# A change to a kernel

A Trainium2 kernel in raw Bass. Each change is traced through the code before it is run; then its result is given, and at the end why.

## The inputs

From the reference program:

~~~python
D_MODEL = 1024
BATCH = 1
SEQ = 256
DEPTH = 2
CTX_LEN = 256
GRID_W = 64
HEAD_DIM = 64
ROPE_THETA = 10000.0
EPS = 1e-6
NEG_INF = -1e30
D_FF = 2816
N_BRANCH = 4
BRANCH_W = 256
WA_Q_HEADS = 4
WA_KV_HEADS = 2
WA_WINDOW = 128
WA_BLOCK = 128
NA_HEADS = 4
NA_ROWS = 8
NA_COLS = 16
NA_QCOLS = 16
NA_KCOLS = 32
GA_Q_HEADS = 4
GA_KV_HEADS = 2
GA_BLOCK = 128
SSM_HEADS = 4
SSM_HEAD_DIM = 64
SSM_GROUPS = 2
SSM_STATE = 128
SSM_CONV = 5
SSM_CHUNK = 128
SSM_INNER = SSM_HEADS * SSM_HEAD_DIM
SSM_CONV_CH = SSM_INNER + 2 * SSM_GROUPS * SSM_STATE
IN_SIZES = (WA_Q_HEADS * HEAD_DIM, WA_KV_HEADS * HEAD_DIM, WA_KV_HEADS * HEAD_DIM,
            NA_HEADS * HEAD_DIM, NA_HEADS * HEAD_DIM, NA_HEADS * HEAD_DIM,
            GA_Q_HEADS * HEAD_DIM, GA_KV_HEADS * HEAD_DIM, GA_KV_HEADS * HEAD_DIM,
            SSM_INNER, SSM_CONV_CH, 2 * SSM_HEADS,
            N_BRANCH * D_MODEL)
kernel_name = 'hybrid_flow_backbone'
~~~

The reference program's inputs, by name, type and shape:

~~~text
x: float32 [1, 256, 1024]
c: float32 [1, 1024]
ctx: float32 [1, 256, 1024]
c_ctx: float32 [1024]
w_mod: float32 [2, 1024, 9216]
b_mod: float32 [2, 9216]
norm_ffn1: float32 [2, 1024]
ffn1_w_gate: float32 [2, 1024, 2816]
ffn1_w_up: float32 [2, 1024, 2816]
ffn1_w_down: float32 [2, 2816, 1024]
norm_mix: float32 [2, 1024]
w_in: float32 [2, 1024, 6920]
b_gate: float32 [2, 4096]
attn_sink: float32 [2, 4]
na_rpb: float32 [2, 4, 15, 31]
qk_norm_q: float32 [2, 64]
qk_norm_k: float32 [2, 64]
ssm_conv_w: float32 [2, 5, 768]
ssm_conv_b: float32 [2, 768]
ssm_dt_bias: float32 [2, 2, 4]
ssm_a_log: float32 [2, 2, 4]
ssm_d: float32 [2, 4]
ssm_norm: float32 [2, 256]
w_branch: float32 [2, 4, 256, 1024]
w_out: float32 [2, 1024, 1024]
norm_ffn2: float32 [2, 1024]
ffn2_w_gate: float32 [2, 1024, 2816]
ffn2_w_up: float32 [2, 1024, 2816]
ffn2_w_down: float32 [2, 2816, 1024]
final_norm: float32 [1024]
~~~

## The kernel

This version passes the check below. Parts that the changes do not touch are left out, as marked.

~~~python
from contextlib import ExitStack
import numpy as np
import concourse.bass as bass
from concourse import mybir
F32 = mybir.dt.float32
F32R = mybir.dt.float32r
ALU = mybir.AluOpType
ACT = mybir.ActivationFunctionType
AX_X = mybir.AxisListType.X
P = 128
LAYERS = 2
D = 1024
DC = D // P
LAT, CTX = 256, 256
TOK = LAT + CTX
FF = 2816
HD = 64
EPS = 1e-6
NEG = -1e30
BIG = 8.0
SCALE = HD ** -0.5
GRID_W, NA_ROWS, NA_COLS = 64, 8, 16
ROWS = LAT // GRID_W
CONV = 5
DT_COL = 2816
GATE_COL = DT_COL + 8
MOD_CHUNKS = 9 * DC
AQ, AK, AV, BQ, BK, BV, CQ, CK, CV, Z, XS, SB_, SC_ = 0, 2, 3, 4, 6, 8, 10, 12, 13, 14, 16, 18, 20
IN_CHUNKS = 22
QCHUNKS = [AQ, AQ + 1, BQ, BQ + 1, CQ, CQ + 1, Z, Z + 1]
KCHUNKS = [c for c in range(IN_CHUNKS) if c not in QCHUNKS]
VCHUNKS = [AV, BV, BV + 1, CV]
NORMED = [CQ, CQ + 1, CK]
ROTATED = [CQ, CQ + 1, CK, AQ, AQ + 1, AK]
SWAPPED = [AK, CK]
IN_ORDER = [XS, XS + 1, SB_, SB_ + 1, SC_, SC_ + 1, CQ, CQ + 1, CK, AQ, AQ + 1, AK, AV, BV, BV + 1, CV,
            Z, Z + 1, BQ, BQ + 1, BK, BK + 1]
PREP = {0: [("conv", 0)], 1: [("conv", 1)], 2: [("conv", 2)], 3: [("conv", 3)], 4: [("conv", 4)], 5: [("conv", 5)],
# ... lines 39 to 42 left out
V_BMOD, V_NORM, V_BGATE = 0, 72, 96
V_CONVW, V_CONVB, V_SNORM, V_QG, V_KG, V_FIN = 0, 30, 36, 38, 39, 40
PACK2 = 48
CONST_COLS = {}
# ... lines 47 to 52 left out
CONSTS = _at
FIRST_CONSTS = CONST_COLS["ones"][1]
def constants():
    c = np.zeros((P, CONSTS), np.float32)
    def put(name, a):
        lo, hi = CONST_COLS[name]
        c[:a.shape[0], lo:hi] = a
# ... lines 60 to 78 left out
    put("wmask", np.concatenate([np.where(np.abs(t * P + p - k) <= 128, 0.0, NEG) for t in range(2)], 1).astype(np.float32))
    qc, kc = p % GRID_W, k % GRID_W
    start = np.clip(qc - NA_COLS // 2, 0, GRID_W - NA_COLS)
    ok = (kc >= start) & (kc < start + NA_COLS)
    put("nvalid", np.where(ok, BIG, 0.0).astype(np.float32))
    put("nneg", np.where(ok, 0.0, NEG).astype(np.float32))
    pos = np.arange(LAT)
    axes = np.stack([pos // GRID_W, pos % GRID_W], 0).astype(np.float32)
    inv = (np.float32(1.0) / (np.float32(10000.0) ** (np.arange(HD // 4, dtype=np.float32) * np.float32(4.0) / np.float32(HD)))).astype(np.float32)
    ang = np.zeros((P, LAT), np.float32)
# ... lines 89 to 97 left out
class Signal:
    def __init__(self, nc, ctx, name, values, by=1):
        self.sem = ctx.enter_context(nc.semaphore(name))
        self.name, self.values, self.by, self.count = name, values, by, 0
    def done(self, ins, step=None):
        ins.then_inc(self.sem, self.by)
        self.count += self.by
        self.values[self.name, step] = self.count
    def mark(self, step):
        self.values[self.name, step] = self.count
    def wait(self, eng, step):
        eng.wait_ge(self.sem, self.values.get((self.name, step), self.by))
class Unit:
    def __init__(self, kind, rows, dmas):
        self.kind, self.rows, self.dmas = kind, rows, dmas
SLOTS = 4
SLOT_ROWS = 10
PARTS = [(0, 8), (8, 8), (16, 6)]
MOD_FIRST = 16
MOD_AT = {(0, 1, 0): (0, 16, 1), (0, 1, 1): (0, 32, 1), (0, 1, 2): (0, 48, 2),
          (0, 2, 0): (1, 0, 1), (0, 2, 1): (1, 16, 1), (0, 2, 2): (1, 32, 1),
          (1, 1, 0): (1, 44, 1), (1, 1, 2): (1, 60, 1)}
PORTIONS = {(0, "in"): (0, 2 * DC, (0,), ()), (0, "gate"): (2 * DC, 3 * DC, (), (0,)), (0, "rest"): (3 * DC, 9 * DC, (1, 2), (1, 2)),
# ... lines 121 to 123 left out
    def stage(name, n, kind, rows, dmas=1):
        first[name] = len(units)
        units.extend(Unit(kind, rows, dmas) for _ in range(n))
# ... lines 127 to 149 left out
def build(nc, values, x, c, ctx_tokens, c_ctx, w_mod, b_mod, norm_ffn1, ffn1_w_gate, ffn1_w_up, ffn1_w_down,
          norm_mix, w_in, b_gate, attn_sink, na_rpb, qk_norm_q, qk_norm_k, ssm_conv_w, ssm_conv_b, ssm_dt_bias,
          ssm_a_log, ssm_d, ssm_norm, w_branch, w_out, norm_ffn2, ffn2_w_gate, ffn2_w_up, ffn2_w_down, final_norm,
          consts, out):
# ... lines 154 to 156 left out
    with ExitStack() as ctx:
        def sb(name, shape, dt=F32, where=ctx):
            return where.enter_context(nc.sbuf_tensor(name, shape, dt))
        def signal(name, by=1):
            return Signal(nc, ctx, name, values, by)
        X = sb("X", [P, DC, TOK])
# ... lines 163 to 167 left out
        cst = sb("cst", [P, CONSTS])
# ... lines 169 to 203 left out
        with ExitStack() as region:
            Q = sb("Q", [P, 8, TOK], F32, region)
            with ExitStack() as mixer:
                K = sb("K", [P, 14, TOK], F32, mixer)
# ... lines 208 to 219 left out
        bias_rows = nc.dram_tensor("bias_rows", (LAYERS, 4, 2 * ROWS - 1, GRID_W, P), F32, kind="Internal").ap()
        mod_rows = nc.dram_tensor("mod_rows", (LAYERS, 2, 4, MOD_CHUNKS * P), F32, kind="Internal").ap()
        bank = [ctx.enter_context(nc.psum_tensor(f"bank{b}", [P, TOK], F32)) for b in range(8)]
        def const(name):
            lo, hi = CONST_COLS[name]
            return cst[:, lo:hi]
        def chunk(c):
            return Q[:, QCHUNKS.index(c)] if c in QCHUNKS else K[:, KCHUNKS.index(c)]
        loaded = [ctx.enter_context(nc.semaphore(f"loaded{s}")) for s in range(SLOTS)]
        unit_done = ctx.enter_context(nc.semaphore("unit_done"))
        hi_made = ctx.enter_context(nc.semaphore("hi_made"))
        lo_made = ctx.enter_context(nc.semaphore("lo_made"))
        silu_done = ctx.enter_context(nc.semaphore("silu_done"))
        inner_made = ctx.enter_context(nc.semaphore("inner_made"))
        inner_hi_made = ctx.enter_context(nc.semaphore("inner_hi_made"))
        inner_lo_made = ctx.enter_context(nc.semaphore("inner_lo_made"))
        added = ctx.enter_context(nc.semaphore("added"))
        gate_done = ctx.enter_context(nc.semaphore("gate_done"))
        gated = ctx.enter_context(nc.semaphore("gated"))
        branch_added = ctx.enter_context(nc.semaphore("branch_added"))
        mod_copied = ctx.enter_context(nc.semaphore("mod_copied"))
        mod_stored = ctx.enter_context(nc.semaphore("mod_stored"))
        mod_loads = signal("mod_loads", 16)
        mod_turned = signal("mod_turned")
        start_loads = signal("start_loads", 16)
        const_loads = signal("const_loads", 16)
        cond_loads = signal("cond_loads", 16)
        pack_loads = signal("pack_loads", 16)
        layer_loads = signal("layer_loads", 16)
        bias_loads = signal("bias_loads", 16)
        rows_written = signal("rows_written", 16)
        out_stored = signal("out_stored", 16)
        pe_start = signal("pe_start")
# ... lines 253 to 255 left out
        squares = signal("squares")
# ... lines 257 to 265 left out
        prep_done = signal("prep_done")
# ... lines 267 to 304 left out
        def attention_tasks(last_layer):
            return [(br, h, st, qt) for br in range(3) for h in range(4) for st in range(1 if last_layer else 2) for qt in range(2)]
        SOURCES = (2, 3, 0, 1)
        def first_part(last_layer, t):
            per = 1 if last_layer else 2
            return t // per if t % per == 0 else None
        def second_part(last_layer, t):
            per = 1 if last_layer else 2
            return t // per if t % per == per - 1 else None
        def spread_head(slot):
            return slot // 5 if slot is not None and slot % 5 == 0 and slot < 20 else None
        def source_step(slot):
            if slot is None or slot < 0 or slot >= 20 or slot % 5 == 0:
                return None
            h, i = slot // 5, slot % 5 - 1
            return 4 * h + i, h, SOURCES[i]
        def behind(slot, lag):
            return None if slot is None else slot - lag
        def value_column(br, h):
            return (h // 2 * HD, P + h * HD, 3 * P + h // 2 * HD)[br]
        def dve_link(dve, ins):
            dve_chain.done(ins, dve_chain.count)
            dve.wait_ge(dve_chain.sem, dve_chain.count)
        def act_link(act, ins):
            act_chain.done(ins, act_chain.count)
            act.wait_ge(act_chain.sem, act_chain.count)
        block = ctx.enter_context(nc.Block())
        def tokens(l, name):
            return LAT if l == LAYERS - 1 and name in ("q", "merge", "ffn2") else TOK
        def in_tokens(l, c):
            return tokens(l, "q") if c in QCHUNKS or c >= SC_ else TOK
        def streams(n):
            return range(n // LAT)
# ... lines 338 to 350 left out
        COND_AT = 256 + 2 * PACK2
        def start_chunks(i):
            return range(2 * i, 2 * i + 2)
        TURN_AT = 5
        def next_norm(l, name):
            if name == (1, 2):
                return (l, "mix"), TOK
            if name == "out":
                return (l, 2), tokens(l, "ffn2")
            if name == (2, 2):
                return ((l + 1, 1), TOK) if l + 1 < LAYERS else (("final", 0), LAT)
            return None, 0
        n_roots = {next_norm(l, name)[0]: 3 * l + i for l in range(LAYERS) for i, name in enumerate([(1, 2), "out", (2, 2)])}
        def next_modulation(l, name, d):
            if (l, name, d) == (0, (1, 0), 0):
                return [(0, "gate")]
            if name == (1, 2) and d == TURN_AT:
                return [(l, "rest")]
            return [(l + 1, "in")] if name == (2, 2) and d == TURN_AT and l + 1 < LAYERS else []
        @block.sync
        def _(sp):
            def columns(w, l, col, rows=None, row0=0):
                v = w[l].rearrange("(c p) n -> p c n", p=P)
                if rows is not None:
                    v = v[:, row0:row0 + rows, :]
                return v[:, :, bass.ds(col, P)]
            def load(u, i, per, *sources):
                unit = units[u]
                if u >= SLOTS or not isinstance(i, int):
                    old = units[u - SLOTS + per[0]]
                    if old.kind == "mod":
                        sp.wait_ge(unit_done, u - SLOTS + 1 + i * per[0])
                    else:
                        sp.wait_ge(lo_made, old.product - per[1] + 1 + i * per[1])
                for rows, src in sources:
                    sp.dma_start(raw[unit.slot][:, rows[0]:rows[1], :], src).then_inc(loaded[unit.slot], 16)
            def stage(u0, n, source):
                for j in range(SLOTS):
                    load(u0 + j, 0, (0, 0), *source(j))
                turns = (n - SLOTS) // SLOTS
                if turns > 0:
                    with sp.Fori(1, turns + 1) as i:
                        for j in range(SLOTS):
                            load(u0 + j, i, (SLOTS, SLOTS), *source(i * SLOTS + j))
                for j in range(SLOTS * (turns + 1), n):
                    load(u0 + j, 0, (0, 0), *source(j))
            cond_loads.done(sp.dma_start(cond_in[0:DC, :], c.rearrange("a (r c) -> (a r) c", c=P)))
            cond_loads.done(sp.dma_start(cond_in[DC:2 * DC, :], c_ctx.rearrange("(r c) -> r c", c=P)), "all")
            for l in range(LAYERS):
                if l == 0:
                    stage(first["mod"], MOD_FIRST, lambda j: [((0, DC), columns(w_mod, 0, j * P))])
                for ffn in (1, 2):
                    wg, wu, wd = ffn_weights[ffn]
                    if ffn == 2:
# ... lines 405 to 407 left out
                        def merge_unit(k, d, i):
                            load(u0 + k, i, (SLOTS, SLOTS) if not isinstance(i, int) else (0, 0),
                                 ((0, DC), columns(w_in, l, GATE_COL + k * D + d * P)),
                                 ((DC, DC + 2), w_branch[l, k].rearrange("(c p) n -> p c n", p=P)[:, :, bass.ds(d * P, P)]))
                        for k in range(4):
                            merge_unit(k, 0, 0)
# ... lines 414 to 422 left out
                        def turn_loads(i, per):
                            for j in range(4):
                                for q in range(ahead):
                                    load(u0 + step * j + q, i, per, ((0, DC), columns(
                                        w_mod, extra[0], i * (4 * ahead * P) + (extra[1] + ahead * j + q) * P)))
                                load(u0 + step * j + step - 1, i, per,
                                     ((0, DC), columns((wg, wu)[j % 2], l, i * (2 * P) + (c0 + j // 2) * P)))
# ... lines 430 to 437 left out
        def split_hi(act, n, i=0, per=(0, 0)):
            if n >= len(product_units):
                return
            unit = units[product_units[n]]
            act.wait_ge(loaded[unit.slot], unit.loaded + i * (16 * unit.dmas * per[0] // SLOTS))
            if n >= 2:
                act.wait_ge(unit_done, product_units[n - 2] + 1 + i * per[0])
            act.activation(w_hi[n % 2][:, 0:unit.rows, :], raw[unit.slot][:, 0:unit.rows, :], ACT.Copy).then_inc(hi_made, 1)
        def split_lo(dve, n, i=0, per=(0, 0)):
            if n >= len(product_units):
                return
            unit = units[product_units[n]]
            dve.wait_ge(hi_made, n + 1 + i * per[1])
            dve.tensor_tensor(w_lo[n % 2][:, 0:unit.rows, :], raw[unit.slot][:, 0:unit.rows, :],
                              w_hi[n % 2][:, 0:unit.rows, :].bitcast(F32), ALU.subtract).then_inc(lo_made, 1)
        def turns(eng, n_turns, body):
            body(0)
            if n_turns > 2:
                with eng.Fori(1, n_turns - 1) as i:
                    body(i)
            if n_turns > 1:
                body(n_turns - 1)
        def at(u0, j, i, step=1):
            j = step * j + step - 1
            return (u0 + 4 * step * i + j, 0, (0, 0)) if isinstance(i, int) else (u0 + j, i, (4 * step, 4))
        def step_of(l, ffn, part):
            return 1 + MOD_AT[l, ffn, part][2] if (l, ffn, part) in MOD_AT else 1
# ... lines 465 to 470 left out
        portion_fours = {(0, "in"): MOD_FIRST // 4, (0, "gate"): mod_first[0, 1, 1], (0, "rest"): mod_first[0, 2, 0],
                         (1, "in"): mod_first[1, 1, 0], (1, "rest"): mod_first["end"]}
        @block.tensor
        def _(pe):
            def product(u, i, per, psum, rows, rhs, before=None, row0=0, signal_it=True):
# ... lines 476 to 487 left out
            def first_pair(a, b, n, key, between=None):
                for u, i, per in (a, b):
                    pe.wait_ge(lo_made, units[u].product + 1 + i * per[1])
                for step in range(DC + 2):
                    for which, ((u, _, _), k) in enumerate(((a, step), (b, step - 2))):
                        if not 0 <= k < DC:
                            continue
                        if which == 0:
                            h_made.wait(pe, (*key, k))
                        s = units[u].product % 2
                        psum, hi, lo = bank[which][:, 0:n], h_hi[:, k, 0:n], h_lo[:, k, 0:n]
                        pe.matmul(psum, w_hi[s][:, k, :], hi, start=(k == 0), stop=False)
                        pe.matmul(psum, w_hi[s][:, k, :], lo, start=False, stop=False)
                        mm = pe.matmul(psum, w_lo[s][:, k, :], hi, start=False, stop=(k == DC - 1))
                        if k == DC - 1:
                            mm.then_inc(unit_done, 1)
                            if which == 0 and between:
                                between()
            def h_rhs(n):
                return lambda k: (h_hi[:, k, 0:n], h_lo[:, k, 0:n])
            def sum_square(key, n, k):
                squares.wait(pe, (key, k))
                mm = pe.matmul(bank[6][:, 0:n], const("ones"), wa[:, k % 2, 0:n], start=(k == 0), stop=(k == DC - 1))
                sums.done(mm, (key, k))
            def modulation(u, i, per, j, m):
                unit = units[u]
                pe.wait_ge(loaded[unit.slot], unit.loaded + i * (16 * per[0] // SLOTS))
                if j == 0 and m is not None:
                    pe.wait_ge(mod_copied, m)
                for k in range(DC):
                    rows = slice(32 * (k % 4), 32 * (k % 4) + 32)
                    mm = pe.matmul(bank[7][rows, j * P:(j + 1) * P], cact[:, k, :], raw[unit.slot][:, k, :],
                                   start=(k < 4), stop=(k >= 4))
                mm.then_inc(unit_done, 1)
            def turn_modulation(l, portion):
                mod_loads.wait(pe, (l, portion))
                r0, r1, _, _ = PORTIONS[l, portion]
                n = r1 - r0
                pe.wait_ge(mod_copied, portion_fours[l, portion])
                for s in range(2):
                    for j in range(4):
                        mm = pe.matmul(bank[7][:, s * MOD_CHUNKS + r0:s * MOD_CHUNKS + r1], scores_flat[0:n, (4 * s + j) * P:(4 * s + j + 1) * P],
                                       const("ident")[0:n, 0:n], start=(j == 0), stop=(j == 3))
                mod_turned.done(mm, (l, portion))
# ... lines 532 to 559 left out
            def between(l, name, d):
                key, n = next_norm(l, name)
                if key and d > 0:
                    sum_square(key, n, d - 1)
                for args in next_modulation(l, name, d):
                    turn_modulation(*args)
                if key and d == DC - 1:
                    sum_square(key, n, d)
            def down(l, ffn, part, n):
                u0, a0 = first["down", l, ffn, part], add_first[l, (ffn, part)]
                rows = PARTS[part][1]
                last = inner_first[l, ffn, part] + rows
                for d in range(DC):
                    if a0 + d >= 2:
                        pe.wait_ge(added, a0 + d - 1)
                    product(u0 + d, 0, (0, 0), bank[4 + d % 2][:, 0:n], rows, lambda k: (inner_hi[:, k, 0:n], inner_lo[:, k, 0:n]),
                            (lambda k: pe.wait_ge(inner_lo_made, last - rows + k + 1)) if d == 0 else None)
                    between(l, (ffn, part), d)
            def prepare(l, step, i):
# ... lines 579 to 625 left out
                elif step == "cum":
                    prepared.wait(pe, (l, "tok", 0))
                    act_prepared.wait(pe, (l, "swap", 0))
                    for st in range(2):
                        n_mm = 0
                        for j in range(2):
                            for src, tri in ((tokf, "trif"), (tokb, "trib")):
                                strip = const(tri)[:, P - j * P:P - j * P + LAT]
                                mm = pe.matmul(bank[5][0:8, st * LAT:(st + 1) * LAT], src[:, 2 * st + j, :], strip,
                                               start=(n_mm == 0), stop=(n_mm == 3))
                                n_mm += 1
                elif step == "tot":
                    prepared.wait(pe, (l, "x", 0))
                    for j in range(2):
                        mm = pe.matmul(bank[6][:, 0:8], const("ones"), tok[:, 2 + j, 8:16], start=(j == 0), stop=(j == 1))
                elif step == "cumtok":
                    prepared.wait(pe, (l, "cum", 0))
                    for t in range(4):
                        mm = pe.transpose(bank[4][:, t * 8:t * 8 + 8], dt_t[:, t * P:(t + 1) * P], const("ident")[0:8, 0:8])
                else:
                    return
                prep_done.done(mm, (l, step, i))
            cond_loads.wait(pe, "all")
            const_loads.wait(pe, "first")
            pe_start.done(pe.transpose(bank[0][:, COND_AT:COND_AT + 2 * DC], cond_in[:, :], const("ident")[0:2 * DC, 0:2 * DC]), "cond")
            def turn_packs():
                start_loads.wait(pe, "all")
                for l in range(LAYERS):
                    pe.transpose(bank[0][:, l * P:(l + 1) * P], pack1[:, l, :], const("ident"))
                for l in range(LAYERS):
                    mm = pe.transpose(bank[0][:, 256 + l * PACK2:256 + (l + 1) * PACK2], pack2[:, l, :], const("ident")[0:PACK2, 0:PACK2])
                pe_start.done(mm, "packs")
            for l in range(LAYERS):
                last_layer = l == LAYERS - 1
                if l == 0:
                    cond_ready.wait(pe, "c")
                    cleared.wait(pe, "all")
                    for i in range(MOD_FIRST // 4):
                        for j in range(4):
                            modulation(*at(first["mod"], j, i), j, i or None)
                        if i == 1:
                            turn_packs()
                        for k in start_chunks(i):
                            if k == 0:
                                pack_loads.wait(pe, "all")
                            if k >= 3:
                                start_copied.wait(pe, ("x", k - 3))
                            for t in range(4):
                                mm = pe.transpose(bank[1 + k % 3][:, t * P:(t + 1) * P], x_in[:, t, k * P:(k + 1) * P], const("ident"))
                            pe_start.done(mm, ("x", k))
                            if k > 0:
                                sum_square((0, 1), TOK, k - 1)
                    sum_square((0, 1), TOK, DC - 1)
                    turn_modulation(0, "in")
                for part in range(len(PARTS)):
                    up(l, 1, part, TOK)
                    down(l, 1, part, TOK)
                u0 = first["in", l]
                for pos, c in enumerate(IN_ORDER):
                    if pos >= 4:
                        projected.wait(pe, (l, IN_ORDER[pos - 4]))
                    if pos == 0:
                        pe.wait_ge(inner_made, inner_first[l, 1, 2] + PARTS[2][1])
                        first_pair((u0, 0, (0, 0)), (u0 + 1, 0, (0, 0)), TOK, (l, "mix"))
                    if pos >= 2:
                        product(u0 + pos, 0, (0, 0), bank[pos % 4][:, 0:in_tokens(l, c)], DC, h_rhs(in_tokens(l, c)))
                    for step, i in PREP.get(pos, ()):
                        prepare(l, step, i)
                tasks = attention_tasks(last_layer)
                n_tasks = len(tasks)
                n = tokens(l, "q")
                def mix(job):
                    br, h, st, _ = tasks[2 * job]
                    if job >= 1:
                        y_stored.wait(pe, (l, job - 1))
                    turned_copied.wait(pe, (l, 2 * job + 1))
                    row = HD * (h % 2)
                    v0 = value_column(br, h)
                    tiles = range(4) if st == 0 else range(2, 4)
                    for t in tiles:
                        mm = pe.matmul(bank[4][row:row + HD, 0:LAT], v_tok[:, t, v0:v0 + HD], turned_probs[job % 2][:, t, :],
                                       start=(t == tiles[0]), stop=(t == tiles[-1]))
                    mixed.done(mm, (l, job))
                def spread_sums(h, r):
                    if h > 0 or r > 0:
                        spread.wait(pe, (l, h - 1 + r, 1 - r))
                    mm = pe.matmul(bank[6][:, :], const("sel")[0:8, (4 * r + h) * P:(4 * r + h + 1) * P], dt_t[:, :],
                                   start=True, stop=True)
                    cum_spread.done(mm, (l, h, r))
                for t in range(n_tasks + 5):
                    head = spread_head(first_part(last_layer, t))
                    if t == 0:
                        projected.wait(pe, (l, IN_ORDER[-1]))
                        act_prepared.wait(pe, (l, "swap", 0))
                        prepared.wait(pe, (l, "cumtok", 0))
                    if head is not None:
                        spread_sums(head, 0)
                    if t < n_tasks:
                        br, h, st, qt = tasks[t]
                        if t >= 2:
                            exped.wait(pe, (l, t - 2))
                        row = HD * (h % 2)
                        q = chunk((AQ, BQ, CQ)[br] + h // 2)[row:row + HD, st * LAT + qt * P:st * LAT + (qt + 1) * P]
                        if br == 1:
                            k = chunk(BK + h // 2)
                        elif h // 2 == h % 2:
                            k = chunk((AK, None, CK)[br])
                        else:
                            k = k_swap[:, br // 2]
                        keys = slice(0, TOK) if st == 0 else slice(LAT, TOK)
                        mm = pe.matmul(bank[t % 2][:, 0:TOK - keys.start], q, k[row:row + HD, keys], start=True, stop=True)
                        scored.done(mm, (l, t))
                    if 2 <= t < n_tasks + 2:
                        s = t - 2
                        if s >= 2:
                            turned_copied.wait(pe, (l, s - 2))
                        normalised.wait(pe, (l, s))
                        for kt in range(4 if tasks[s][2] == 0 else 2):
                            mm = pe.transpose(bank[2 + s % 2][:, kt * P:(kt + 1) * P], probs[:, s % 2, kt * P:(kt + 1) * P], const("ident"))
                        turned.done(mm, (l, s))
                    if t % 2 == 0 and 0 <= (t - 4) // 2 < n_tasks // 2:
                        mix((t - 4) // 2)
                    slot = second_part(last_layer, t)
                    head = spread_head(slot)
                    if head is not None:
# ... lines 751 to 761 left out
                    if found:
# ... lines 763 to 766 left out
                        weighed.wait(pe, (l, step))
                        row = HD * (h % 2)
                        mm = pe.matmul(bank[7][row:row + HD, 0:nn], x_tok[:, s, h * HD:(h + 1) * HD], weighed_by[step % 2][:, 0:nn],
                                       start=(step % 4 == 0), stop=(step % 4 == 3))
                        ssm_done.done(mm, (l, step))
# ... lines 772 to 814 left out
        def _(act):
            def square(key, n, k):
                if k >= 2:
                    sums.wait(act, (key, k - 2))
                squares.done(act.activation(wa[:, k % 2, 0:n], X[:, k, 0:n], ACT.Square), (key, k))
            def root(key, psum_signal, step, psum, dst, scale):
                psum_signal.wait(act, step)
                roots.done(act.activation(dst, psum, ACT.Sqrt, bias=eps_col[0:psum.shape[0], 0:1], scale=scale), key)
            def norm_block(l, which, n, mod_i):
                root((l, which), sums, ((l, which), DC - 1), bank[6][:, 0:n], rstd[:, 0:n], 1.0 / D)
                vectors.wait(act, (l, "in" if mod_i == 0 else "rest"))
                for k in range(DC):
                    normed.wait(act, (l, which, k))
                    for st in streams(n):
                        cols = slice(st * LAT, (st + 1) * LAT)
                        ins = act.activation(h_hi[:, k, cols], wa[:, k % 2, cols], ACT.Identity,
                                             bias=mod[:, 3 * mod_i * DC + k, st:st + 1])
                    h_hi_made.done(ins, (l, which, k))
            def up(l, ffn, part, n):
# ... lines 834 to 836 left out
                def body(i):
                    straight = isinstance(i, int)
                    for j in range(4):
# ... lines 840 to 850 left out
                        if j % 2 == 1:
                            act.wait_ge(inner_made, i * 2 + (c + 1))
                            act.activation(inner_hi[:, bass.ds(i * 2 + j // 2, 1), 0:n], wb[:, (j // 2) % 2:(j // 2) % 2 + 1, 0:n],
                                           ACT.Copy).then_inc(inner_hi_made, 1)
                turns(act, PARTS[part][1] // 2, body)
            def copy_modulation(done, m):
                act.wait_ge(unit_done, done)
                if not (isinstance(m, int) and m == 0):
                    act.wait_ge(mod_stored, m * 32)
                act.activation(mod_row[:, :], bank[7][:, :], ACT.Copy).then_inc(mod_copied, 1)
            def block_splits(l, name, u0):
                key, n = next_norm(l, name)
                for d in range(DC):
                    if key and d == 0:
                        act.activation(early_root[:, n_roots[key]:n_roots[key] + 1], eps_col[:, 0:1], ACT.Sqrt)
                    split_hi(act, units[u0].product + d + 2)
                    if key:
                        act.wait_ge(added, add_first[l, name] + d + 1)
                        square(key, n, d)
            def prepare(l, step, i):
# ... lines 871 to 892 left out
                elif step == "dt":
# ... lines 894 to 899 left out
                    soft.done(act.activation(da_t[:, :], dt_t[:, :], ACT.Ln, bias=const("ones")[0:8, 0:1]), (l, "dt"))
            const_loads.done(act.dma_start(cst[:, 0:FIRST_CONSTS], consts[:, 0:FIRST_CONSTS]), "first")
            pack_loads.done(act.dma_start(x_in[:, 0:2, :], x[0].rearrange("(t p) d -> p t d", p=P)))
            pack_loads.done(act.dma_start(x_in[:, 2:4, :], ctx_tokens[0].rearrange("(t p) d -> p t d", p=P)), "all")
            start_loads.done(act.dma_start(pack1[0:MOD_CHUNKS, :, :], b_mod.rearrange("l (r c) -> r l c", c=P)))
            for n, w in enumerate((norm_ffn1, norm_mix, norm_ffn2)):
# ... lines 906 to 917 left out
            for l in range(LAYERS):
                start_loads.done(act.dma_start(pack2[V_FIN:V_FIN + DC, l, :], final_norm.rearrange("(r c) -> r c", c=P)))
            start_loads.mark("all")
            cleared.wait(act, "all")
            pe_start.wait(act, "cond")
            for st in range(2):
                cond_ready.done(act.activation(cact[:, :, st], bank[0][:, COND_AT + st * DC:COND_AT + (st + 1) * DC], ACT.Silu), "c")
            for l in range(LAYERS):
                last_layer = l == LAYERS - 1
                if l == 0:
                    for i in range(MOD_FIRST // 4):
# ... lines 929 to 934 left out
                        for k in start_chunks(i):
# ... lines 936 to 938 left out
                            square((0, 1), TOK, k)
                    const_loads.done(act.dma_start(cst[:, FIRST_CONSTS:CONSTS], consts[:, FIRST_CONSTS:CONSTS]), "all")
                    for s in range(2):
                        split_hi(act, s)
# ... lines 943 to 950 left out
                for pos, c in enumerate(IN_ORDER):
                    n = in_tokens(l, c)
                    split_hi(act, units[u0 + pos].product + 2)
                    act.wait_ge(unit_done, u0 + pos + 1)
                    src = bank[pos % 4][:, 0:n]
                    if XS <= c < XS + 6:
                        i = c - XS
                        if i >= 2:
                            convolved.wait(act, (l, i - 2))
                        else:
                            pads_cleared.wait(act, l)
                        ins = act.activation(padded[i % 2][:, 0:n // LAT, 2:2 + LAT], src.rearrange("p (s t) -> p s t", t=LAT), ACT.Copy)
                    else:
                        ins = act.activation(chunk(c)[:, 0:n], src, ACT.Silu if c in (Z, Z + 1) else ACT.Copy)
                    projected.done(ins, (l, c))
                    for step, i in PREP.get(pos, ()):
# ... lines 967 to 970 left out
                def store_y(job):
                    br, h, st, _ = tasks[2 * job]
                    row = HD * (h % 2)
                    mixed.wait(act, (l, job))
                    y_stored.done(act.activation(chunk((AQ, BQ, CQ)[br] + h // 2)[row:row + HD, st * LAT:(st + 1) * LAT],
                                                 bank[4][row:row + HD, 0:LAT], ACT.Copy), (l, job))
                def copy_spread(h, r):
                    cum_spread.wait(act, (l, h, r))
                    if h > 0:
                        decay_arg.wait(act, (l, 4 * h - 1, r))
                    spread.done(act.activation(wa[:, r, :], bank[6][:, :], ACT.Copy), (l, h, r))
# ... lines 982 to 1045 left out
                def merge_turn(d):
                    straight = isinstance(d, int)
                    for k in range(4):
                        _, ii, per = at(u0, k, d)
                        split_hi(act, n0 + k + 2 + (4 * d if straight else 0), ii, per)
                        act.wait_ge(unit_done, u0 + k + 1 + d * 4)
                        if not (straight and d == 0 and k < 2):
                            act.wait_ge(gated, d * 4 + (g0 + k - 1))
                        act.activation(wa[:, k % 2, 0:n], bank[k][:, 0:n], ACT.Sigmoid,
                                       bias=vec1[:, l, bass.ds(d + (V_BGATE + k * DC), 1)]).then_inc(gate_done, 1)
                turns(act, DC, merge_turn)
                for k in range(DC):
# ... lines 1058 to 1074 left out
        def _(dve):
            def link(ins):
                dve_link(dve, ins)
            def split_h(key, n, source, k):
                h_hi_made.wait(dve, (*key, k))
                h_made.done(dve.tensor_tensor(h_lo[:, k, 0:n], source, h_hi[:, k, 0:n].bitcast(F32), ALU.subtract), (*key, k))
# ... lines 1081 to 1104 left out
            def up(l, ffn, part, n):
# ... lines 1106 to 1108 left out
                def body(i):
                    straight = isinstance(i, int)
                    for j in range(4):
# ... lines 1112 to 1121 left out
                        if j % 2 == 1:
                            dve.wait_ge(inner_hi_made, i * 2 + (c + 1))
                            at_chunk = bass.ds(i * 2 + j // 2, 1)
                            dve.tensor_tensor(inner_lo[:, at_chunk, 0:n], wb[:, b:b + 1, 0:n],
                                              inner_hi[:, at_chunk, 0:n].bitcast(F32), ALU.subtract).then_inc(inner_lo_made, 1)
                turns(dve, PARTS[part][1] // 2, body)
            def add_block(l, name, u0, n, gate_i):
                for d in range(DC):
                    split_lo(dve, units[u0 + d].product + 2)
                    for args in next_modulation(l, name, d):
                        modulation_vectors(*args)
                    dve.wait_ge(unit_done, u0 + d + 1)
                    for st in streams(n):
                        cols = slice(st * LAT, (st + 1) * LAT)
                        ins = dve.scalar_tensor_tensor(out=X[:, d, cols], in0=bank[4 + d % 2][:, cols], scalar=gatev[:, gate_i, d, st:st + 1],
                                                       in1=X[:, d, cols], op0=ALU.mult, op1=ALU.add)
                    ins.then_inc(added, 1)
# ... lines 1139 to 1155 left out
            def prepare(l, step, i):
                if step in ("v", "rope", "x", "tok", "cum", "tot", "cumtok"):
                    prep_done.wait(dve, (l, step, i))
                if step == "conv":
# ... lines 1160 to 1164 left out
                    for j in range(CONV):
                        src = padded[i % 2][:, 0:nn // LAT, j:j + LAT]
                        w = vec2[:, l, V_CONVW + 6 * j + i:V_CONVW + 6 * j + i + 1]
                        if j == 0:
                            ins = dve.tensor_scalar(acc, src, w, None, ALU.mult)
                        else:
                            ins = dve.scalar_tensor_tensor(out=acc, in0=src, scalar=w, in1=acc, op0=ALU.mult, op1=ALU.add)
                        if j < CONV - 1:
                            link(ins)
# ... lines 1174 to 1209 left out
                elif step == "cumtok":
# ... lines 1211 to 1213 left out
                    prepared.done(ins, (l, "cumtok", 0))
            start_loads.wait(dve, "all")
            for l in range(LAYERS):
                for g in range(2):
# ... lines 1218 to 1222 left out
            for l in range(LAYERS):
# ... lines 1224 to 1320 left out
                y_made.wait(dve, (l, 7))
                u0 = first["merge", l]
                n0, g0 = units[u0].product, l * 4 * DC
                def merge_turn(d):
                    straight = isinstance(d, int)
                    for k in range(4):
                        _, ii, per = at(u0, k, d)
                        split_lo(dve, n0 + k + 2 + (4 * d if straight else 0), ii, per)
                        dve.wait_ge(unit_done, u0 + k + 1 + d * 4)
                        dve.wait_ge(gate_done, d * 4 + (g0 + k + 1))
                        merged = Q[:, bass.ds(d, 1), 0:nq]
                        work = wb[:, k % 2:k % 2 + 1, 0:nq]
                        branch = bank[4 + k][:, 0:nq].unsqueeze(1)
                        gate = wa[:, k % 2:k % 2 + 1, 0:nq]
                        if k == 1 and not (straight and d == 0):
                            dve.wait_ge(branch_added, d * 3 + 3 * l * DC)
                        dve.tensor_tensor(merged if k == 0 else work, gate, branch, ALU.mult).then_inc(gated, 1)
                        if k > 0:
                            dve.wait_ge(gated, d * 4 + (g0 + k + 1))
                            if k > 1:
                                dve.wait_ge(branch_added, d * 3 + (3 * l * DC + k - 1))
                            dve.tensor_tensor(merged, merged, work, ALU.add).then_inc(branch_added, 1)
                turns(dve, DC, merge_turn)
                for k in range(DC):
                    split_h((l, "merged"), nq, Q[:, k, 0:nq], k)
                add_block(l, "out", first["out", l], nq, 1)
                n = tokens(l, "ffn2")
                norm_block(l, 2, n, 2)
                for part in range(len(PARTS)):
                    up(l, 2, part, n)
                    add_block(l, (2, part), first["down", l, 2, part], n, 2)
            roots.wait(dve, "final")
            link(dve.reciprocal(rstd[:, 0:LAT], rstd[:, 0:LAT]))
            for k in range(DC):
                normed.done(dve.scalar_tensor_tensor(out=X[:, k, 0:LAT], in0=X[:, k, 0:LAT], scalar=vec2[:, 0, V_FIN + k:V_FIN + k + 1],
                                                     in1=rstd[:, 0:LAT], op0=ALU.mult, op1=ALU.mult), ("final", k))
        @block.gpsimd
        def _(pool):
            pool.memset(eps_col[:, :], EPS)
            pool.memset(tokf[:, :, :], 0.0)
            pool.memset(tokb[:, :, :], 0.0)
            cleared.done(pool.memset(cact[:, :, :], 0.0), "all")
            def store_modulation(l, chunk0, m):
                pool.wait_ge(mod_copied, m + 1)
                for s in range(2):
                    pool.dma_start(mod_rows[l, s, :, bass.ds(chunk0 * P, 4 * P)], mod_row[s::32, :]).then_inc(mod_stored, 16)
            def load_modulation(l, portion):
                pool.wait_ge(mod_stored, 32 * portion_fours[l, portion])
                r0, r1, _, _ = PORTIONS[l, portion]
                if portion != "in":
                    mod_turned.wait(pool, (l, "gate" if (l, portion) == (0, "rest") else "in"))
                elif l > 0:
                    y_made.wait(pool, (l - 1, 7))
                mod_loads.done(pool.dma_start(scores_flat[0:r1 - r0, :].rearrange("r (q c) -> r q c", c=P),
                                              mod_rows[l].rearrange("s j (r c) -> r (s j) c", c=P)[r0:r1]), (l, portion))
            def small_loads(l):
                if l > 0:
                    y_made.wait(pool, (l - 1, 7))
                layer_loads.done(pool.dma_start(sink8[:, :], attn_sink[l:l + 1, :].to_broadcast([P, 4])))
                layer_loads.done(pool.dma_start(dtv[:, 0:1], ssm_dt_bias[l].rearrange("a (b o) -> (a b) o", o=1)))
                layer_loads.done(pool.dma_start(dtv[:, 1:2], ssm_a_log[l].rearrange("a (b o) -> (a b) o", o=1)))
                layer_loads.done(pool.dma_start(wdt_raw[:, :, :], w_in[l].rearrange("(c p) n -> p c n", p=P)[:, :, DT_COL:GATE_COL]), l)
                if l == 0:
                    rows_written.wait(pool, "all")
                for h in range(4):
                    for qr in range(ROWS):
                        t, a = qr // 2, qr % 2
                        src = bass.AP(bias_rows.tensor, bias_rows[l, h, ROWS - 1 - qr, 0, NA_COLS - 1:NA_COLS].offset,
                                      [[P - 1, GRID_W], [GRID_W * P, ROWS], [1, GRID_W]])
                        bias_loads.done(pool.dma_start(
                            nbias[a * GRID_W:(a + 1) * GRID_W, h, t, :].rearrange("p (r c) -> p r c", r=ROWS), src), l)
            for l in range(LAYERS):
                for h in range(4):
                    row = na_rpb[l, h, NA_ROWS - ROWS, 0:1]
                    src = bass.AP(row.tensor, row.offset, [[2 * NA_COLS - 1, 2 * ROWS - 1], [0, GRID_W], [1, P]])
                    rows_written.done(pool.dma_start(bias_rows[l, h], src), "all")
            def neighbourhood_bias(l):
                const_loads.wait(pool, "all")
                bias_loads.wait(pool, l)
                tiles = [(h, t) for h in range(4) for t in range(2)]
                for h, t in tiles:
                    pool_chain.done(pool.tensor_tensor(nbias[:, h, t, :], nbias[:, h, t, :], const("nvalid"), ALU.mult), (l, h, t))
                for h, t in tiles:
                    pool_chain.wait(pool, (l, h, t))
                    bias_ready.done(pool.tensor_tensor(nbias[:, h, t, :], nbias[:, h, t, :], const("nneg"), ALU.add), l)
            small_loads(0)
            with pool.Fori(0, MOD_FIRST // 4) as i:
                store_modulation(0, i * 4, i)
            load_modulation(0, "in")
            for key in sorted(MOD_AT):
                l, chunk0, ahead = MOD_AT[key]
                if key == (0, 1, 1):
                    load_modulation(0, "gate")
                    neighbourhood_bias(0)
                if key == (0, 2, 0):
                    load_modulation(0, "rest")
                if key == (1, 1, 0):
                    load_modulation(1, "in")
                    small_loads(1)
                    neighbourhood_bias(1)
                m0 = mod_first[key]
                with pool.Fori(0, PARTS[key[2]][1] // 2 * ahead) as i:
                    store_modulation(l, i * 4 + chunk0, i + m0)
            load_modulation(1, "rest")
_INS = ['x', 'c', 'ctx', 'c_ctx', 'w_mod', 'b_mod', 'norm_ffn1', 'ffn1_w_gate', 'ffn1_w_up', 'ffn1_w_down',
        'norm_mix', 'w_in', 'b_gate', 'attn_sink', 'na_rpb', 'qk_norm_q', 'qk_norm_k', 'ssm_conv_w', 'ssm_conv_b',
        'ssm_dt_bias', 'ssm_a_log', 'ssm_d', 'ssm_norm', 'w_branch', 'w_out', 'norm_ffn2', 'ffn2_w_gate',
        'ffn2_w_up', 'ffn2_w_down', 'final_norm']
_OUTS = [((1, LAT, D), 'float32')]
def kernel(**inputs):
    import numpy as _np
    import concourse.bacc as _bacc
    from concourse import mybir as _mybir
    from concourse.bass_utils import run_bass_kernel_spmd as _run
    arrays = {f"in_{name}_dram": _np.ascontiguousarray(inputs[name]) for name in _INS}
    arrays["in_consts_dram"] = constants()
    values = {}
    for _ in range(2):
        nc = _bacc.Bacc("TRN2", target_bir_lowering=False, num_devices=1)
        args = [nc.dram_tensor(n, a.shape, _mybir.dt.from_np(a.dtype), kind="ExternalInput").ap() for n, a in arrays.items()]
        for i, (shape, dtype) in enumerate(_OUTS):
            args.append(nc.dram_tensor(f"out_{i}_dram", shape, _mybir.dt.from_np(_np.dtype(dtype)), kind="ExternalOutput").ap())
        build(nc, values, *args)
    r = _run(nc, [arrays], core_ids=[0])
    return r.results[0]["out_0_dram"]
~~~

## The check

Each version is built for the chip and then run in the instruction-level simulator with its race detector on. The run must end, and the outputs must be finite and agree with the reference within bounds. A version can fail by a data race, a semaphore race, a deadlock, NaN or inf, wrong values, a read of memory that it has not written, or a refusal by the build. The simulator fills memory that was never written with NaN and refuses most reads of bytes that still belong to an earlier tile.

## Change 1, to the kernel above

~~~diff
--- before.py
+++ after.py
@@ -1380,6 +1380,8 @@
                 layer_loads.done(pool.dma_start(dtv[:, 0:1], ssm_dt_bias[l].rearrange("a (b o) -> (a b) o", o=1)))
                 layer_loads.done(pool.dma_start(dtv[:, 1:2], ssm_a_log[l].rearrange("a (b o) -> (a b) o", o=1)))
                 layer_loads.done(pool.dma_start(wdt_raw[:, :, :], w_in[l].rearrange("(c p) n -> p c n", p=P)[:, :, DT_COL:GATE_COL]), l)
+            def neighbourhood_bias(l):
+                const_loads.wait(pool, "all")
                 if l == 0:
                     rows_written.wait(pool, "all")
                 for h in range(4):
@@ -1389,13 +1391,6 @@
                                       [[P - 1, GRID_W], [GRID_W * P, ROWS], [1, GRID_W]])
                         bias_loads.done(pool.dma_start(
                             nbias[a * GRID_W:(a + 1) * GRID_W, h, t, :].rearrange("p (r c) -> p r c", r=ROWS), src), l)
-            for l in range(LAYERS):
-                for h in range(4):
-                    row = na_rpb[l, h, NA_ROWS - ROWS, 0:1]
-                    src = bass.AP(row.tensor, row.offset, [[2 * NA_COLS - 1, 2 * ROWS - 1], [0, GRID_W], [1, P]])
-                    rows_written.done(pool.dma_start(bias_rows[l, h], src), "all")
-            def neighbourhood_bias(l):
-                const_loads.wait(pool, "all")
                 bias_loads.wait(pool, l)
                 tiles = [(h, t) for h in range(4) for t in range(2)]
                 for h, t in tiles:
@@ -1407,21 +1402,26 @@
             with pool.Fori(0, MOD_FIRST // 4) as i:
                 store_modulation(0, i * 4, i)
             load_modulation(0, "in")
+            for l in range(LAYERS):
+                for h in range(4):
+                    row = na_rpb[l, h, NA_ROWS - ROWS, 0:1]
+                    src = bass.AP(row.tensor, row.offset, [[2 * NA_COLS - 1, 2 * ROWS - 1], [0, GRID_W], [1, P]])
+                    rows_written.done(pool.dma_start(bias_rows[l, h], src), "all")
             for key in sorted(MOD_AT):
                 l, chunk0, ahead = MOD_AT[key]
                 if key == (0, 1, 1):
                     load_modulation(0, "gate")
-                    neighbourhood_bias(0)
                 if key == (0, 2, 0):
                     load_modulation(0, "rest")
+                    neighbourhood_bias(0)
                 if key == (1, 1, 0):
                     load_modulation(1, "in")
                     small_loads(1)
-                    neighbourhood_bias(1)
                 m0 = mod_first[key]
                 with pool.Fori(0, PARTS[key[2]][1] // 2 * ahead) as i:
                     store_modulation(l, i * 4 + chunk0, i + m0)
             load_modulation(1, "rest")
+            neighbourhood_bias(1)
 _INS = ['x', 'c', 'ctx', 'c_ctx', 'w_mod', 'b_mod', 'norm_ffn1', 'ffn1_w_gate', 'ffn1_w_up', 'ffn1_w_down',
         'norm_mix', 'w_in', 'b_gate', 'attn_sink', 'na_rpb', 'qk_norm_q', 'qk_norm_k', 'ssm_conv_w', 'ssm_conv_b',
         'ssm_dt_bias', 'ssm_a_log', 'ssm_d', 'ssm_norm', 'w_branch', 'w_out', 'norm_ffn2', 'ffn2_w_gate',
~~~

### Trace

1. Hunks, in order.
   - Hunk 1: `small_loads` now ends after the `wdt_raw` load. The `rows_written` wait and the `nbias` DMAs go into `neighbourhood_bias`, behind `const_loads.wait(pool, "all")`.
   - Hunk 2: the eight `bias_rows` writes and the old `def` line leave their place before `small_loads(0)`.
   - Hunk 3: the eight writes now follow `load_modulation(0, "in")`. `neighbourhood_bias(0)` moves from key (0,1,1) to (0,2,0), after the "rest" load. `neighbourhood_bias(1)` moves from key (1,1,0) to after `load_modulation(1, "rest")`.
   - Touched: `bias_rows`, `nbias`, `rows_written`, `bias_loads`, `pool_chain`, `bias_ready`. No PSUM bank, shape or allocation changes.

2. Is every `bias_rows` element landed before it is read? Each of 2 layers × 4 heads does `rows_written.done(..., "all")`, adding 16, so "all" records 128. The `l == 0` branch waits for 128 before the first `nbias` DMA is issued. All eight writes precede it on Pool, since the first call is at key (0,2,0). 128 is the full total, so partial counts of several DMAs cannot stand in for one. Layer 1 has no wait of its own, but its rows 4 to 7 are inside the 128, and the layer-0 call runs earlier on the same sequencer.

3. `bias_loads`: 4 heads × 4 `qr` = 16 DMAs, 256 per layer. The waits are 256 for layer 0 and 512 for layer 1. Layer 1's DMAs are issued only after 256 was met, so no increment of one layer can serve the other's wait. The Trainium skill says in its DMA page that only the full increment means all data landed; both waits are at full totals.

4. In the compute, `nvalid` and `nneg` need the second constants load; `const_loads.wait(pool, "all")` stands first in the function. First pair (0,0) to last (3,1): a mult marks `pool_chain`, its wait precedes the add, and `bias_ready` is raised per add. The operands are SBUF tensors, legal on GpSimd, and this body is unchanged.

5. Does removing the `y_made` wait from in front of layer 1's `nbias` DMAs open a write-after-read? They formerly sat below `y_made.wait(pool, (l - 1, 7))` in `small_loads(1)`. That wait still executes at key (1,1,0), and also in `load_modulation(1, "in")`. The new call is later in Pool's program, so the DMAs are issued behind the same wait. The attention lines that read `nbias` are left out, but the guard is no weaker than before.

6. Can the later layer-0 bias deadlock? Sorted keys run (0,1,0), (0,1,1), (0,1,2), (0,2,0). Before the new call Pool must pass `mod_stored >= 32 * mod_first[0,2,0]` and `mod_turned` "gate". The gate turn is issued in `down(0,1,0)` at d=0. The stores up to that boundary come from the opening modulation stage and from modulation keyed to the FFN1 parts of layer 0, through part 2. None needs layer 0's attention. The "rest" load is issued before the bias call, so PE's `mod_loads` wait at part 2, d=5, does not depend on the bias. The call itself waits only on constants, the rows, its own DMAs and its own multiplies. Key (0,2,0)'s stores follow, and their units belong to FFN2.

7. And layer 1? `load_modulation(1, "rest")` needs `mod_turned` (1,"in"), issued by PE at layer 0's `down(0,2,2)` d=5, and the stores through "end", whose last key is (1,1,2), FFN1 of layer 1. All precede layer 1's attention, and PE's "rest" turn needs only the DMA issued before the bias call. No cycle forms.

8. Could another tensor own `nbias` bytes at the new times? The allocation line is left out. Before, layer 0's data was written at the start and stayed live until attention; layer 1's was written after `y_made` (0,7) and stayed live through layer 1's FFN1. The new write times lie inside those spans, so nothing that passed could be using the bytes then.

9. New neighbours: the `bias_rows` writes now follow the `scores_flat` load and may overlap the next `mod_rows` stores. The DRAM tensors and semaphores differ. `small_loads(0)` loses its `rows_written` wait but no longer reads the rows; `layer_loads` keeps its count of four DMAs, 64 per layer. The loop variable `l` is rebound by `l, chunk0, ahead = MOD_AT[key]` before use.

10. The riskiest new access is the late layer-1 DMA into `nbias`, closed by `y_made.wait(pool, (l - 1, 7))` earlier on Pool; next is the read of `bias_rows`, closed by `rows_written` at 128. The unseen consumer of `bias_ready` is the residual doubt: a wait placed before the attention could matter. On the printed lines, a pass is the forecast.

Verdict before the run: it passes the check (chance of passing: 92 in 100).

### Result

The version failed with a data race.

~~~text
RaceCondition: Single-core race (core 0)
READ(cst) without proper synchronization with prior op WRITE(cst) that updates const_loads to 32, but this READ only waited on const_loads >= 16. The prior op is SDMA packets on HWDGE queue of Activation (qActDynamicHW) engines 0,1,2,3,4,5,6,7,8,9,10,11,12,13,14,15 (#19 on engine 0).
Prior Instruction I-12964 : ACT DMACopy out=[dt.float32@cst_set+256:[[4736, 128], [1, 4480]]] in=[dt.float32@in_consts_dram_set+256:[[4736, 128], [1, 4480]]] queue=qActDynamicHW mode=Copy oob_is_err=True cce_op=AluOpType.bypass single_packet=False ant_dge_precooked=True  update:S[const_loads]+=16
Current Instruction I-4084 :  PE Matmult wait:S[squares]>=17 out=[dt.float32@bank5_set:[[512, 128], [1, 512]]] in=[dt.float32@wa_set:[[1024, 128], [1, 512]], dt.float32@cst_set+256:[[4736, 128], [1, 128]]] start_tensor_calc=True stop_tensor_calc=True tile_size=(128, 128) tile_position=(0, 0)  update:S[prep_done]++1
~~~

## Trying a fix

The Activation queue's second constants DMA raises `const_loads` to 32 and writes `cst` from column 256. The PE matmul reads columns 256 to 383, but PE itself waited only for 16, through `const_loads.wait(pe, "first")`. Before the change, `neighbourhood_bias(0)` made Pool wait for 32 at key (0,1,1), ahead of the "rest" load for which PE waits in `turn_modulation`; that ordered PE indirectly. Moving the call behind the "rest" load at key (0,2,0) cut this link. `squares` at 17 means 8 for (0,1), 8 for "mix", then the first in the mixer, so the reader is likely in the left-out lines of `prepare`. PE needs its own wait for 32. Before `first_pair` of "mix" it also precedes "trif", "trib", "sel" and engines fed by the mixer's products.

~~~diff
--- before.py
+++ after.py
@@ -687,4 +687,5 @@
                     if pos == 0:
                         pe.wait_ge(inner_made, inner_first[l, 1, 2] + PARTS[2][1])
+                        const_loads.wait(pe, "all")
                         first_pair((u0, 0, (0, 0)), (u0 + 1, 0, (0, 0)), TOK, (l, "mix"))
                     if pos >= 2:
~~~

PE now passes 32 before any mixer product, so its constant reads follow the DMA directly, and work waiting on those products follows too. ACT issues that DMA in its layer-0 start, before FFN1, so the wait closes no cycle. No later increment of `const_loads` exists and no count changes. What remains is a left-out reader, or a consumer of `nbias`, that relied on the old Pool order; the explicit signals make that unlikely. Chance of passing: 90 in 100.

The patched version passed the check.

The run confirms that PE's own wait for the second constants load cures the race, with no deadlock or wrong values behind it; the patched version was not run on a chip. It keeps the whole change. The first two projections read no constants yet wait too, as the passing kernel already made them do through Pool. That DVE reads follow through PE's products rests partly on left-out lines.

## Why change 1 failed

The deciding rule is in the Trainium skill's DMA page: only the full completion increment shows that a DMA's data has landed, so a wait for the first load's count says nothing of the second. The passing kernel had a second indirect path besides the "rest" load: the stores of key `(0, 1, 1)`, through `mod_stored` and `mod_copied`. The hazard is real on a chip, even though the load is issued before FFN1.

The trace in hindsight. Step 1 listed what the change touches and left out `const_loads`, although its only wait on Pool moved with the function. What step 4 says of Pool is true, but it stopped short: it took `const_loads.wait(pool, "all")` only as protection for Pool's own reads. Step 6 followed the delayed call for deadlock, but never asked what the stores of `(0, 1, 1)` and `(0, 1, 2)` had carried to ACT and PE while the wait stood ahead of them. It even noted that the "rest" load is now issued before the bias call, and took that only as a help against deadlock.

The printed code pointed to the gap, though the column order of the constants is left out. The only printed PE wait on `const_loads` is for "first", and `FIRST_CONSTS = CONST_COLS["ones"][1]` bounds that load, yet PE uses `const("trif")`, `const("trib")` and `const("sel")`. Asking how PE learns that ACT's second constants load has landed leads to Pool's moved wait.

Step 10 took the late `nbias` DMA as the riskiest access, when the risk lay in an unchanged PE read. The counts 128, 256 and 512 stand.

To carry over. When a change moves a semaphore wait later on one engine, list the other engines' accesses to the guarded data and check whether their order came only through increments that this engine issued between the old place of the wait and the new one.
